# A change to a kernel

A Trainium2 kernel in Tile. Each change is traced through the code before it is run; then its result is given, and at the end why.

## The inputs

From the reference program:

~~~python
D_MODEL = 2048
BATCH = 1
SEQ = 256
DEPTH = 1
MIX_WIDTH = D_MODEL
ATTN_WIDTH = MIX_WIDTH // 2
CONV_WIDTH = MIX_WIDTH - ATTN_WIDTH
DIFF_HEAD_DIM = 64
DIFF_V_DIM = 2 * DIFF_HEAD_DIM
N_DIFF_HEADS = ATTN_WIDTH // DIFF_V_DIM
IN_COLS = 3 * ATTN_WIDTH + 2 * CONV_WIDTH
CONV_KERNEL = 31
D_FF = 5632
ROPE_THETA = 10000.0
Q_BLOCK = 128
RMS_EPS = 1e-6
LN_EPS = 1e-5
FFN_RESIDUAL_WEIGHT = 0.5
N_MOD = 9
POS_OFFSET_MAX = 1024
kernel_name = 'hybrid_diffattn_conformer_macaron_block'
_drawn_inputs = setup_inputs
def setup_inputs(seed: int = 0) -> dict:
    key = jax.random.key(seed)
    ks = jax.random.split(key, 32)
    f32 = jnp.float32
    D, F, L = D_MODEL, D_FF, DEPTH
    def nrm(k, shape, s):
        return jax.random.normal(k, shape, f32) * s
    gate_offset = jnp.repeat(jnp.tile(jnp.array([0.0, 0.0, 1.0], f32), 3), D)
    positions = (jnp.arange(SEQ, dtype=jnp.int32)[None, :]
                 + jax.random.randint(ks[2], (BATCH, 1), 0, POS_OFFSET_MAX, dtype=jnp.int32))
    return {
        'x': nrm(ks[0], (BATCH, SEQ, D), 1.0),
        'c': nrm(ks[1], (BATCH, D), 1.0),
        'positions': positions,
        'w_ada': nrm(ks[3], (L, D, N_MOD * D), 0.1 * D ** -0.5),
        'b_ada': nrm(ks[4], (L, N_MOD * D), 0.02) + gate_offset,
        'ffn1_norm': 1.0 + nrm(ks[5], (L, D), 0.02),
        'ffn1_w_gu': nrm(ks[6], (L, D, 2 * F), D ** -0.5),
        'ffn1_w_down': nrm(ks[7], (L, F, D), F ** -0.5),
        'mix_norm': 1.0 + nrm(ks[8], (L, D), 0.02),
        'w_in': nrm(ks[9], (L, D, IN_COLS), D ** -0.5),
        'q_norm': 1.0 + nrm(ks[10], (L, DIFF_HEAD_DIM), 0.02),
        'k_norm': 1.0 + nrm(ks[11], (L, DIFF_HEAD_DIM), 0.02),
        'lambda_q1': nrm(ks[12], (L, DIFF_HEAD_DIM), 0.1),
        'lambda_k1': nrm(ks[13], (L, DIFF_HEAD_DIM), 0.1),
        'lambda_q2': nrm(ks[14], (L, DIFF_HEAD_DIM), 0.1),
        'lambda_k2': nrm(ks[15], (L, DIFF_HEAD_DIM), 0.1),
        'subln': 1.0 + nrm(ks[16], (L, DIFF_V_DIM), 0.02),
        'conv_w': nrm(ks[17], (L, CONV_KERNEL, CONV_WIDTH), CONV_KERNEL ** -0.5),
        'conv_b': nrm(ks[18], (L, CONV_WIDTH), 0.02),
        'conv_ln_g': 1.0 + nrm(ks[19], (L, CONV_WIDTH), 0.02),
        'conv_ln_b': nrm(ks[20], (L, CONV_WIDTH), 0.02),
        'w_out': nrm(ks[21], (L, MIX_WIDTH, D), MIX_WIDTH ** -0.5),
        'ffn2_norm': 1.0 + nrm(ks[22], (L, D), 0.02),
        'ffn2_w_gu': nrm(ks[23], (L, D, 2 * F), D ** -0.5),
        'ffn2_w_down': nrm(ks[24], (L, F, D), F ** -0.5),
    }
def setup_inputs(seed=0):
    import zlib
    import numpy as np
    out = dict(_drawn_inputs(seed))
    spreads = {}
    factors = {'ffn1_norm': 5.569,
     'mix_norm': 3.45,
     'q_norm': 6.116,
     'k_norm': 6.576,
     'lambda_q2': 200.0,
     'subln': 155.055,
     'conv_b': 14.206,
     'conv_ln_g': 179.092,
     'conv_ln_b': 186.564,
     'ffn2_norm': 29.802,
     'lambda_q1': 3.284}
    for name, (base, spread) in spreads.items():
        noise = np.random.default_rng([zlib.crc32(name.encode()), seed]).standard_normal(out[name].shape)
        drawn = base * np.exp(spread * noise) if base else spread * noise
        out[name] = __import__('jax').numpy.asarray(drawn.astype(out[name].dtype))
    for name, factor in factors.items():
        out[name] = (out[name] * factor).astype(out[name].dtype)
    return out
~~~

## The kernel

This version passes the check below.

~~~python
from collections import deque
from contextlib import ExitStack, nullcontext
import numpy as np
import concourse.bass as bass
import concourse.tile as tile
from concourse import mybir
from concourse._compat import with_exitstack
F32 = mybir.dt.float32
F32R = mybir.dt.float32r
BF16 = mybir.dt.bfloat16
I32 = mybir.dt.int32
AF = mybir.ActivationFunctionType
ALU = mybir.AluOpType
AX = mybir.AxisListType
P = 128
D = 2048
S = 256
NT = 2
KT = 16
F = 5632
NCH = 22
NFT = 44
H = 8
DH = 64
CK = 31
UNITS = 3
ADA_OUT = 0.8
PRE = 3
DVE_COLS = 4
TAPS = 7
RMS_EPS = 1e-6
LN_EPS = 1e-5
LAM_INIT = 0.8 - 0.6 * float(np.exp(-0.3 * 0))
NEG = -1e30
_COLS = {}
def _cols():
    pos = 0
    for name, n in (("bada", 144), ("n1", 16), ("nm", 16), ("n2", 16), ("convw", 8 * CK), ("convb", 8),
                    ("lng", 8), ("lnb", 8), ("subln", 1), ("qn", DH), ("kn", DH), ("lam", 4 * DH),
                    ("inv", 32), ("ident", P), ("mask", P)):
        _COLS[name] = (pos, n)
        pos += n
    return pos
NCOLS = _cols()
@with_exitstack
def block_kernel(ctx: ExitStack, tc: tile.TileContext, x_in, c_in, pos_in, w_ada, small, w_gu1, w_dn1,
                 w_in, w_out, w_gu2, w_dn2, out):
    nc = tc.nc
    const = ctx.enter_context(tc.tile_pool(name="const", bufs=1))
    blkp = ctx.enter_context(tc.tile_pool(name="blkp", bufs=32))
    rawp = ctx.enter_context(tc.tile_pool(name="rawp", bufs=4))
    whp = ctx.enter_context(tc.tile_pool(name="whp", bufs=4))
    wlp = ctx.enter_context(tc.tile_pool(name="wlp", bufs=4))
    tmpp = ctx.enter_context(tc.tile_pool(name="tmpp", bufs=6))
    smp = ctx.enter_context(tc.tile_pool(name="smp", bufs=8))
    dramp = ctx.enter_context(tc.tile_pool(name="dramp", bufs=1, space=bass.MemoryType.DRAM))
    accp = ctx.enter_context(tc.tile_pool(name="accp", bufs=6, space=bass.MemoryType.PSUM))
    tpp = ctx.enter_context(tc.tile_pool(name="tpp", bufs=2, space=bass.MemoryType.PSUM))
    uid = [0]
    def nm(s):
        uid[0] += 1
        return f"{s}_{uid[0]}"
    def blk(shape, dtype=F32):
        return blkp.tile(shape, dtype, tag="blk", name=nm("blk"))
    def tmp(shape, dtype=F32):
        return tmpp.tile(shape, dtype, tag="tmp", name=nm("tmp"))
    def sm(shape, tag="sm"):
        return smp.tile(shape, F32, tag=tag, name=nm(tag))
    def acc_tile(shape=(P, 512)):
        return accp.tile(list(shape), F32, tag="acc", name=nm("acc"))
    def tp_tile(shape=(P, 512)):
        return tpp.tile(list(shape), F32, tag="tp", name=nm("tp"))
    c_bc = const.tile([P, D], F32, name="c_bc")
    c_row = [blk([1, 1024]) for _ in range(2)]
    ones_r = tmp([1, P])
    nc.gpsimd.memset(ones_r, 1.0)
    for i in range(2):
        nc.sync.dma_start(out=c_row[i], in_=c_in[:, i * 1024:(i + 1) * 1024])
        for j in range(2):
            pc = acc_tile()
            nc.tensor.matmul(pc, ones_r, c_row[i][:, j * 512:(j + 1) * 512], start=True, stop=True)
            o = (2 * i + j) * 512
            nc.scalar.activation(out=c_bc[:, o:o + 512], in_=pc, func=AF.Silu)
    cst = const.tile([P, NCOLS], F32, name="cst")
    pos_i = const.tile([P, NT], I32, name="pos_i")
    def col(name):
        p0, n = _COLS[name]
        return cst[:, p0:p0 + n]
    ident = col("ident")
    identb = const.tile([P, P], BF16, name="identb")
    maskb = const.tile([P, P], BF16, name="maskb")
    half = const.tile([P, 8], F32, name="half")
    nc.gpsimd.memset(half, -0.5)
    def rstd_of(ss, n, count, eps):
        nc.vector.tensor_scalar(out=ss, in0=ss, scalar1=1.0 / count, scalar2=eps, op0=ALU.mult, op1=ALU.add)
        nc.gpsimd.tensor_tensor(out=ss, in0=ss, in1=half[:, :n], op=ALU.pow)
    bg = deque()
    def fill(n):
        while n > 0 and bg:
            bg.popleft()()
            n -= 1
    def drain():
        while bg:
            bg.popleft()()
    ada_cols = {}
    def ada(j):
        g = j // 8
        if j % 8 == 0:
            ada_cols[g] = const.tile([P, 8], F32, name=f"ada{g}")
        raw = rawp.tile([P, D], F32, tag="raw", name=nm("raw"))
        nc.sync.dma_start(out=raw, in_=w_ada[j])
        nc.vector.tensor_tensor_reduce(out=raw, in0=raw, in1=c_bc, scale=1.0, scalar=0.0, op0=ALU.mult,
                                       op1=ALU.add, accum_out=ada_cols[g][:, j % 8:j % 8 + 1])
        if j % 2 == 1:
            p0, o = _COLS["bada"][0] + j - 1, j % 8 - 1
            nc.vector.tensor_add(out=ada_cols[g][:, o:o + 2], in0=ada_cols[g][:, o:o + 2], in1=cst[:, p0:p0 + 2])
    ada_next = [0]
    credit = [0.0]
    def ada_until(j):
        while ada_next[0] < j:
            ada(ada_next[0])
            ada_next[0] += 1
    def ada_share(r, limit):
        credit[0] += r
        while credit[0] >= 1.0:
            credit[0] -= 1.0
            if ada_next[0] < limit:
                ada(ada_next[0])
                ada_next[0] += 1
    mods = {}
    scales = const.tile([P, 3 * KT], F32, name="scales")
    def modulation(base, k, norm):
        if (base, k) not in mods:
            j = base + 2 * k
            a = ada_cols[j // 8]
            G = scales[:, base // 3 + k:base // 3 + k + 1]
            nc.vector.scalar_tensor_tensor(out=G, in0=a[:, j % 8:j % 8 + 1], scalar=1.0, in1=col(norm)[:, k:k + 1],
                                           op0=ALU.add, op1=ALU.mult)
            mods[base, k] = (G, a[:, j % 8 + 1:j % 8 + 2])
        return mods[base, k]
    def gate(base, scale):
        g = sm([P, KT], "gate")
        for i in range(2):
            nc.vector.tensor_scalar(out=g[:, 8 * i:8 * i + 8], in0=ada_cols[base // 8 + i], scalar1=scale,
                                    scalar2=None, op0=ALU.mult)
        tp = tp_tile()
        nc.tensor.transpose(tp[:KT, :P], g, ident)
        row = tmp([KT, P])
        nc.scalar.copy(out=row, in_=tp[:KT, :P])
        line = dramp.tile([KT, P], F32, name=nm("gate_line"))
        nc.sync.dma_start(out=line, in_=row)
        res = []
        for pr in range(2):
            b = blk([P, 2, 512])
            src = line[8 * pr:8 * pr + 8, :].rearrange("k p -> (k p)").partition_broadcast(P)
            nc.sync.dma_start(out=b.rearrange("p a b -> p (a b)"), in_=src)
            res += [b[:, 0, :], b[:, 1, :]]
        return res
    def w_tile(src, held=False):
        raw = rawp.tile([P, 4, 512], F32, tag="raw", name=nm("raw"))
        nc.sync.dma_start(out=raw, in_=src.rearrange("p (k n) -> p k n", k=4))
        parts = []
        for h in range(2):
            hi = blk([P, 2, 512], F32R) if held else whp.tile([P, 2, 512], F32R, tag="whi", name=nm("whi"))
            nc.scalar.copy(out=hi, in_=raw[:, 2 * h:2 * h + 2, :])
            lo = blk([P, 2, 512], F32R) if held else wlp.tile([P, 2, 512], F32R, tag="wlo", name=nm("wlo"))
            nc.vector.tensor_sub(out=lo, in0=raw[:, 2 * h:2 * h + 2, :], in1=hi.bitcast(F32))
            parts.append((hi, lo))
        return lambda j: (parts[j // 2][0][:, j % 2, :], parts[j // 2][1][:, j % 2, :])
    def mm3(acc, a, w, start, stop):
        ah, al = a
        wh, wl = w
        nc.tensor.matmul(acc, ah, wh, start=start, stop=False)
        nc.tensor.matmul(acc, ah, wl, start=False, stop=False)
        nc.tensor.matmul(acc, al, wh, start=False, stop=stop)
    def mm_tile(accs, w, act, k0, start, stop, ts=(0, 1)):
        for j in range(4):
            for t in ts:
                mm3(accs[t], act(k0 + j, t), w(j), start and j == 0, stop and j == 3)
    def split_from_psum(tp, hi, lo):
        nc.scalar.copy(out=hi, in_=tp)
        nc.vector.tensor_sub(out=lo, in0=tp, in1=hi.bitcast(F32))
    x = []
    def square_sum(n, t, dst, vec=False):
        q = tmp([P, 512])
        if vec:
            nc.vector.tensor_tensor_reduce(out=q, in0=x[n][:, t, :], in1=x[n][:, t, :], scale=1.0, scalar=0.0,
                                           op0=ALU.mult, op1=ALU.add, accum_out=dst[:, t, n:n + 1])
            return
        nc.scalar.activation(out=q, in_=x[n][:, t, :], func=AF.Square, accum_out=dst[:, t, n:n + 1])
    class Norm:
        def __init__(self, base, norm, ss_, dve_cols=2):
            self.base, self.norm, self.ss, self.dve_cols = base, norm, ss_, dve_cols
            self.r = [None] * NT
            self.hh, self.hl = [None] * 4, [None] * 4
            self.done = set()
        def rstd(self, t):
            r = sm([P, 1], "rstd")
            nc.vector.tensor_reduce(out=r, in_=self.ss[:, t, :], axis=AX.X, op=ALU.add)
            rstd_of(r, 1, D, RMS_EPS)
            self.r[t] = r
        def begin(self, kb, t, vec):
            if self.r[t] is None:
                self.rstd(t)
            if self.hh[kb] is None:
                self.hh[kb], self.hl[kb] = blk([P, 4, S], F32R), blk([P, 4, S], F32R)
            xn = tmp([P, 512])
            if vec:
                nc.vector.tensor_scalar(out=xn, in0=x[kb][:, t, :], scalar1=self.r[t], scalar2=None, op0=ALU.mult)
            else:
                nc.scalar.activation(out=xn, in_=x[kb][:, t, :], func=AF.Identity, scale=self.r[t])
            tp = tp_tile((P, 4, P))
            for j in range(4):
                nc.tensor.transpose(tp[:, j, :], xn[:, j * P:(j + 1) * P], ident)
            return tp, tmp([P, 4, P])
        def tile(self, st_, kb, t, j):
            tp, hf = st_
            G, SH = modulation(self.base, 4 * kb + j, self.norm)
            hi = self.hh[kb][:, j, t * P:(t + 1) * P]
            nc.vector.tensor_scalar(out=hf[:, j, :], in0=tp[:, j, :], scalar1=G, scalar2=SH, op0=ALU.mult,
                                    op1=ALU.add)
            nc.scalar.copy(out=hi, in_=hf[:, j, :])
            self.last = nc.vector.tensor_sub(out=self.hl[kb][:, j, t * P:(t + 1) * P], in0=hf[:, j, :],
                                             in1=hi.bitcast(F32))
        def piece(self, kb, t, fine=False):
            if (kb, t) in self.done:
                return
            self.done.add((kb, t))
            st_ = self.begin(kb, t, fine)
            if fine:
                for j in range(4):
                    self.tile(st_, kb, t, j)
                return
            tp, hf = st_
            hi = self.hh[kb][:, :, t * P:(t + 1) * P]
            lo = self.hl[kb][:, :, t * P:(t + 1) * P]
            for j in range(4):
                G, SH = modulation(self.base, 4 * kb + j, self.norm)
                if j < self.dve_cols:
                    nc.vector.tensor_scalar(out=hf[:, j, :], in0=tp[:, j, :], scalar1=G, scalar2=SH, op0=ALU.mult,
                                            op1=ALU.add)
                else:
                    nc.scalar.activation(out=hf[:, j, :], in_=tp[:, j, :], func=AF.Identity, scale=G, bias=SH)
            nc.scalar.copy(out=hi, in_=hf)
            nc.vector.tensor_sub(out=lo, in0=hf, in1=hi.bitcast(F32))
        def act(self, k, t):
            sl_ = (slice(None), k % 4, slice(t * P, (t + 1) * P))
            return self.hh[k // 4][sl_], self.hl[k // 4][sl_]
    HOLD = 3
    HOLD_DN = 2
    def ffn(st, w_gu, w_dn, gate_base, ada_a, ada_b, nxt, n_a2):
        base = st.base
        act = st.act
        parts = [None] * NCH
        last_part = [None]
        def stage_a(c, w, accs, ts):
            mm_tile(accs, w, act, 0, True, True, ts)
            if parts[c] is None:
                parts[c] = blk([P, NT, 512])
            for t in ts:
                last_part[0] = nc.scalar.copy(out=parts[c][:, t, :], in_=accs[t])
        def pieces(after=None):
            for kb in range(1, 4 if after else 3):
                if ada_next[0] >= base + 8 * kb + 8:
                    with tc.issue_after(after.ins) if after else nullcontext():
                        for t in range(NT):
                            st.piece(kb, t)
        if not st.done:
            sts = [st.begin(0, t, True) for t in range(NT)]
            accs, ws = [[acc_tile() for _ in range(NT)] for _ in range(3)], []
            for j in range(4):
                ada_until(base + 2 * j + 2)
                if j < 3:
                    ws.append(w_tile(w_gu[j, 0], True))
                for t in range(NT):
                    st.done.add((0, t))
                    st.tile(sts[t], 0, t, j)
            for j in range(4):
                for c in range(3):
                    for t in range(NT):
                        mm3(accs[c][t], act(j, t), ws[c](j), j == 0, j == 3)
            for c in range(3):
                parts[c] = blk([P, NT, 512])
                for t in range(NT):
                    nc.scalar.copy(out=parts[c][:, t, :], in_=accs[c][t])
        else:
            first = [(c, w_tile(w_gu[c, 0], c > 0), [acc_tile() for _ in range(NT)]) for c in range(3)]
            for t in range(NT):
                for c, w, accs in first:
                    stage_a(c, w, accs, (t,))
            with tc.issue_after(st.last.ins):
                ada_share(ada_a[0] * 3, ada_a[1])
        for c in range(3, NCH):
            w = w_tile(w_gu[c, 0])
            stage_a(c, w, [acc_tile() for _ in range(NT)], (0, 1))
            ada_share(ada_a[0], ada_a[1])
            pieces()
        start_of = [1] * NCH
        for c in range(3, 3 + n_a2):
            ada_until(base + 16)
            pieces(last_part[0])
            w = w_tile(w_gu[c, 1])
            accs = [acc_tile() for _ in range(NT)]
            mm_tile(accs, w, act, 4, True, True)
            for t in range(NT):
                nc.vector.tensor_add(out=parts[c][:, t, :], in0=accs[t], in1=parts[c][:, t, :])
            ada_share(ada_a[0], ada_a[1])
            start_of[c] = 2
        aT = [None] * NCH
        def finish(c, accs):
            p = parts[c]
            tp = tp_tile((P, 2, S))
            for t in range(NT):
                nc.vector.tensor_add(out=p[:, t, :], in0=accs[t], in1=p[:, t, :])
                nc.scalar.activation(out=p[:, t, :256], in_=p[:, t, :256], func=AF.Silu)
                nc.vector.tensor_mul(out=p[:, t, 256:], in0=p[:, t, :256], in1=p[:, t, 256:])
                for i in range(2):
                    nc.tensor.transpose(tp[:, i, t * P:(t + 1) * P], p[:, t, 256 + i * P:256 + (i + 1) * P], ident)
            a = blk([P, 2, 2, S], F32R)
            split_from_psum(tp, a[:, 0], a[:, 1])
            aT[c] = a
        groups = [[0, 1, 2]] + [[c] for c in range(3, NCH)]
        pend = []
        for g in groups:
            accs = {c: [acc_tile() for _ in range(NT)] for c in g}
            for pc in range(start_of[g[0]], 4):
                ada_until(base + 8 * pc + 8)
                pieces(last_part[0])
                for c in g:
                    w = w_tile(w_gu[c, pc])
                    mm_tile(accs[c], w, act, 4 * pc, pc == start_of[c], pc == 3)
                    if len(g) > 1:
                        ada_share(ada_a[0], ada_a[1])
                        pieces(last_part[0])
                    else:
                        ada_share(ada_b[0], ada_b[1])
                    if pc == start_of[c]:
                        while pend:
                            finish(*pend.pop(0))
            for c in g:
                pend.append((c, accs[c]))
        def a_act(k, t):
            a = aT[k // 2]
            return a[:, 0, k % 2, t * P:(t + 1) * P], a[:, 1, k % 2, t * P:(t + 1) * P]
        gbc = None
        def evac(n, accs, ts=(0, 1)):
            for t in ts:
                m = tmp([P, 512])
                nc.vector.tensor_mul(out=m, in0=accs[t], in1=gbc[n])
                nc.vector.tensor_add(out=x[n][:, t, :], in0=x[n][:, t, :], in1=m)
                if nxt is None:
                    nc.sync.dma_start(out=out[t * P:(t + 1) * P, n * 512:(n + 1) * 512], in_=x[n][:, t, :])
                else:
                    square_sum(n, t, nxt.ss)
        prev = None
        for n in range(4):
            accs = [acc_tile() for _ in range(NT)]
            held = []
            for pc in range(11):
                hold = n == 3 and pc >= 11 - HOLD_DN
                w = w_tile(w_dn[n, pc], hold and pc == 10)
                ada_share(ada_b[0], ada_b[1])
                if hold:
                    held.append((pc, w))
                    continue
                mm_tile(accs, w, a_act, 4 * pc, pc == 0, pc == 10)
                if pc == 0:
                    while pend:
                        finish(*pend.pop(0))
                    if prev is not None:
                        evac(*prev)
                        prev = None
                if n == 0 and pc == 6 and nxt is norm_m:
                    attention_constants()
                if n == 0 and pc == 2:
                    ada_until(gate_base + 16)
                    gbc = gate(gate_base, 0.5)
            if held:
                if nxt is not None:
                    ada_until(nxt.base + 32)
                for t in range(NT):
                    for pc, w in held:
                        mm_tile(accs, w, a_act, 4 * pc, pc == 0, pc == 10, (t,))
                    evac(n, accs, (t,))
                    if nxt is not None:
                        nxt.piece(0, t, True)
            prev = (n, accs)
    gcs = {}
    nlam = const.tile([P, 1], F32, name="nlam")
    sl = const.tile([P, 1], F32, name="sl")
    lsum = const.tile([P, 2], F32, name="lsum")
    def attention_constants():
        nc.vector.tensor_copy(out=identb, in_=ident)
        nc.vector.tensor_copy(out=maskb, in_=col("mask"))
        pos_f = const.tile([P, NT], F32, name="pos_f")
        nc.vector.tensor_copy(out=pos_f, in_=pos_i)
        ang = const.tile([P, NT, 32], F32, name="ang")
        for t in range(NT):
            nc.vector.tensor_scalar(out=ang[:, t, :], in0=col("inv"), scalar1=pos_f[:, t:t + 1], scalar2=None,
                                    op0=ALU.mult)
        trig = tmp([P, 2, NT, 32])
        two_pi = 2.0 * np.pi
        pieces, rest = [], two_pi
        for bits in (5, 13, 21):
            v = float(np.floor(rest * 2.0 ** bits) / 2.0 ** bits)
            pieces.append(v)
            rest -= v
        pieces.append(float(np.float32(rest)))
        magic = 1.5 * 2.0 ** 23
        for i, (quarter, shift) in enumerate(((0.25, np.pi / 2), (0.0, 0.0))):
            kq = tmp([P, NT, 32])
            nc.vector.tensor_scalar(out=kq, in0=ang, scalar1=1.0 / two_pi, scalar2=quarter, op0=ALU.mult, op1=ALU.add)
            nc.vector.tensor_scalar(out=kq, in0=kq, scalar1=magic, scalar2=None, op0=ALU.add)
            nc.vector.tensor_scalar(out=kq, in0=kq, scalar1=-magic, scalar2=None, op0=ALU.add)
            r = trig[:, i]
            src = ang
            for v in pieces:
                nc.vector.scalar_tensor_tensor(out=r, in0=kq, scalar=-v, in1=src, op0=ALU.mult, op1=ALU.add)
                src = r
            if shift:
                nc.vector.tensor_scalar(out=r, in0=r, scalar1=shift, scalar2=None, op0=ALU.add)
            nc.vector.tensor_scalar(out=r, in0=r, scalar1=3.1415925, scalar2=-3.1415925, op0=ALU.min, op1=ALU.max)
        nc.scalar.activation(out=trig, in_=trig, func=AF.Sin)
        for name, sc in (("qn", 0.125), ("kn", 1.0)):
            g = col(name)
            gc = const.tile([P, NT, DH], F32, name=f"gc_{name}")
            gs = const.tile([P, NT, DH], F32, name=f"gs_{name}")
            for t in range(NT):
                for h2 in range(2):
                    o = slice(32 * h2, 32 * h2 + 32)
                    r = slice(32 - 32 * h2, 64 - 32 * h2)
                    nc.vector.scalar_tensor_tensor(out=gc[:, t, o], in0=trig[:, 0, t, :], scalar=sc, in1=g[:, o],
                                                   op0=ALU.mult, op1=ALU.mult)
                    nc.vector.scalar_tensor_tensor(out=gs[:, t, o], in0=trig[:, 1, t, :], scalar=sc if h2 else -sc,
                                                   in1=g[:, r], op0=ALU.mult, op1=ALU.mult)
            gcs[name] = (gc, gs)
        lam_p = col("lam")
        for i in range(2):
            lt = tmp([P, DH])
            nc.vector.tensor_tensor_reduce(out=lt, in0=lam_p[:, 2 * i * DH:(2 * i + 1) * DH],
                                           in1=lam_p[:, (2 * i + 1) * DH:(2 * i + 2) * DH], scale=1.0, scalar=0.0,
                                           op0=ALU.mult, op1=ALU.add, accum_out=lsum[:, i:i + 1])
        nc.vector.tensor_scalar(out=sl, in0=col("subln"), scalar1=1.0 - LAM_INIT, scalar2=None, op0=ALU.mult)
    norm1 = Norm(0, "n1", sm([P, NT, 4], "ss"))
    norm_m = Norm(48, "nm", sm([P, NT, 4], "ss"), DVE_COLS)
    norm2 = Norm(96, "n2", sm([P, NT, 4], "ss"))
    for n in range(4):
        b = blk([P, NT, 512])
        nc.sync.dma_start(out=b, in_=x_in[:, n * 512:(n + 1) * 512].rearrange("(t p) n -> p t n", p=P))
        x.append(b)
        for t in range(NT):
            square_sum(n, t, norm1.ss, t == 1)
    nc.sync.dma_start(out=cst, in_=small)
    nc.sync.dma_start(out=pos_i, in_=pos_in)
    ffn(norm1, w_gu1, w_dn1, 32, (0.78, 32), (0.67, 96), norm_m, 5)
    st = norm_m
    act = st.act
    upad = [None] * 4
    ytile = [blk([P, 4, S]) for _ in range(2)]
    def conv_tap(cc, i, j):
        ct = 2 * cc + i
        y = ytile[ct // 4][:, ct % 4, :]
        p0 = _COLS["convw"][0] + ct * CK + j
        w = cst[:, p0:p0 + 1]
        u = upad[cc][:, i, j:j + S]
        if j == 0:
            b0 = _COLS["convb"][0] + ct
            nc.scalar.activation(out=y, in_=u, func=AF.Identity, scale=w, bias=cst[:, b0:b0 + 1])
        else:
            nc.vector.scalar_tensor_tensor(out=y, in0=u, scalar=w, in1=y, op0=ALU.mult, op1=ALU.add)
    def conv_chunk(cc, accs):
        tp = tp_tile((P, 2, S))
        for t in range(NT):
            sg = tmp([P, 256])
            nc.scalar.activation(out=sg, in_=accs[t][:, 256:], func=AF.Sigmoid)
            u = tmp([P, 256])
            nc.vector.tensor_mul(out=u, in0=accs[t][:, :256], in1=sg)
            for i in range(2):
                nc.tensor.transpose(tp[:, i, t * P:(t + 1) * P], u[:, i * P:(i + 1) * P], ident)
        ub = blk([P, 2, S + CK - 1])
        nc.gpsimd.memset(ub[:, :, :CK - 1], 0.0)
        nc.scalar.copy(out=ub[:, :, CK - 1:], in_=tp)
        upad[cc] = ub
        for j in range(CK):
            for i in range(2):
                bg.append(lambda i=i, j=j: conv_tap(cc, i, j))
    qT, kz, vv, rq_of = {}, {}, {}, {}
    def qk_chunk(name, g, accs):
        gc, gs = gcs["qn" if name == "q" else "kn"]
        if name == "q":
            dst = blk([P, 4, S])
            qT[g] = dst
        else:
            dst = [blk([P, 4, S]) for _ in range(2)]
            nc.gpsimd.memset(dst[0][DH:, :, :], 0.0)
            nc.gpsimd.memset(dst[1][:DH, :, :], 0.0)
            kz[g] = dst
        for t in range(NT):
            a3 = accs[t].rearrange("p (h d) -> p h d", d=DH)
            sq = tmp([P, 8, DH])
            rs = sm([P, 8], "rs8")
            for i in range(8):
                nc.scalar.activation(out=sq[:, i, :], in_=a3[:, i, :], func=AF.Square, accum_out=rs[:, i:i + 1])
            rstd_of(rs, 8, DH, RMS_EPS)
            if name == "q":
                rq_of[g, t] = rs
            A = tmp([P, 8, DH])
            nc.vector.tensor_mul(out=A, in0=a3, in1=gc[:, t, :].unsqueeze(1).to_broadcast([P, 8, DH]))
            B = tmp([P, 8, DH])
            for h2 in range(2):
                o = slice(32 * h2, 32 * h2 + 32)
                r = slice(32 - 32 * h2, 64 - 32 * h2)
                nc.vector.tensor_mul(out=B[:, :, o], in0=a3[:, :, r],
                                     in1=gs[:, t, o].unsqueeze(1).to_broadcast([P, 8, 32]))
            nc.vector.tensor_add(out=A, in0=A, in1=B)
            if name == "k":
                for i in range(8):
                    nc.scalar.activation(out=A[:, i, :], in_=A[:, i, :], func=AF.Identity, scale=rs[:, i:i + 1])
            tp = tp_tile((P, 4, P))
            Af = A.rearrange("p h d -> p (h d)")
            for i in range(4):
                nc.tensor.transpose(tp[:, i, :], Af[:, i * P:(i + 1) * P], ident)
            ts = slice(t * P, (t + 1) * P)
            if name == "q":
                nc.scalar.copy(out=dst[:, :, ts], in_=tp)
            else:
                nc.scalar.copy(out=dst[0][:DH, :, ts], in_=tp[:DH])
                nc.scalar.copy(out=dst[1][DH:, :, ts], in_=tp[DH:])
    def v_chunk(g, accs):
        v = blk([P, NT, 512])
        for t in range(NT):
            nc.scalar.copy(out=v[:, t, :], in_=accs[t])
        vv[g] = v
    mh, ml = [None] * 4, [None] * 4
    avs = {}
    aTs_of = {}
    def attn_probs(g, qb, hh_):
        nk = qb + 1
        sc = acc_tile((P, 2, S))
        for m in range(2):
            for kb in range(nk):
                o = sc[:, m, kb * P:(kb + 1) * P]
                nc.tensor.matmul(o, qT[g][:, hh_, qb * P:(qb + 1) * P], kz[g][m][:, hh_, kb * P:(kb + 1) * P],
                                 start=True, stop=kb != qb)
                if kb == qb:
                    nc.tensor.matmul(o, identb, maskb, start=False, stop=True)
        nmax = sm([P, 2], "nmax")
        nc.vector.tensor_reduce(out=nmax, in_=sc[:, :, :nk * P], axis=AX.X, op=ALU.max, negate=True)
        rq = rq_of[g, qb][:, 2 * hh_:2 * hh_ + 2]
        nc.vector.tensor_mul(out=nmax, in0=nmax, in1=rq)
        pr = tmp([P, 2, S])
        sums = sm([P, 2], "sums")
        for m in range(2):
            nc.scalar.activation(out=pr[:, m, :nk * P], in_=sc[:, m, :nk * P], func=AF.Exp, bias=nmax[:, m:m + 1],
                                 scale=rq[:, m:m + 1], accum_out=sums[:, m:m + 1])
        nc.vector.reciprocal(out=sums, in_=sums)
        nc.vector.tensor_mul(out=sums[:, 1:2], in0=sums[:, 1:2], in1=nlam)
        nc.scalar.activation(out=pr[:, 1, :nk * P], in_=pr[:, 1, :nk * P], func=AF.Identity, scale=sums[:, 1:2])
        nc.vector.scalar_tensor_tensor(out=pr[:, 0, :nk * P], in0=pr[:, 0, :nk * P], scalar=sums[:, 0:1],
                                       in1=pr[:, 1, :nk * P], op0=ALU.mult, op1=ALU.add)
        tp = tp_tile((P, 2, P))
        for kb in range(nk):
            nc.tensor.transpose(tp[:, kb, :], pr[:, 0, kb * P:(kb + 1) * P], ident)
        if hh_ == 0:
            aTs_of[g, qb] = blk([P, 4, 2, P])
        nc.scalar.copy(out=aTs_of[g, qb][:, hh_, :nk, :], in_=tp[:, :nk, :])
    def attn_av(g, qb, hh_):
        nk = qb + 1
        aTs = aTs_of[g, qb][:, hh_]
        if hh_ == 0:
            avs[(g, qb)] = acc_tile((P, 4, P))
        av = avs[(g, qb)]
        for kb in range(nk):
            nc.tensor.matmul(av[:, hh_, :], aTs[:, kb, :], vv[g][:, kb, hh_ * P:(hh_ + 1) * P],
                             start=kb == 0, stop=kb == nk - 1)
        if hh_ == 3:
            sq = tmp([P, 4, P])
            rs = sm([P, 4], "rs4")
            for i in range(4):
                nc.scalar.activation(out=sq[:, i, :], in_=av[:, i, :], func=AF.Square, accum_out=rs[:, i:i + 1])
            rstd_of(rs, 4, 2 * DH, RMS_EPS)
            on = tmp([P, 4, P])
            for i in range(4):
                nc.scalar.activation(out=on[:, i, :], in_=av[:, i, :], func=AF.Identity, scale=rs[:, i:i + 1])
            tp2 = tp_tile((P, 4, P))
            for i in range(4):
                nc.tensor.transpose(tp2[:, i, :], on[:, i, :], ident)
            if mh[g] is None:
                mh[g], ml[g] = blk([P, 4, S], F32R), blk([P, 4, S], F32R)
            ts = slice(qb * P, (qb + 1) * P)
            hi = mh[g][:, :, ts]
            nc.scalar.activation(out=hi, in_=tp2, func=AF.Identity, scale=sl)
            nc.vector.scalar_tensor_tensor(out=ml[g][:, :, ts], in0=tp2, scalar=sl, in1=hi.bitcast(F32),
                                           op0=ALU.mult, op1=ALU.subtract)
    def conv_ln():
        ones = tmp([P, 1])
        nc.gpsimd.memset(ones, 1.0 / 1024.0)
        def channel_mean(src):
            m = tp_tile((P, NT))
            for t in range(NT):
                for ct in range(8):
                    nc.tensor.matmul(m[:, t:t + 1], src[ct // 4][:, ct % 4, t * P:(t + 1) * P], ones,
                                     start=ct == 0, stop=ct == 7)
            return m
        def spread(v):
            r = tp_tile((P, S))
            for t in range(NT):
                nc.tensor.transpose(r[:, t * P:(t + 1) * P], v[:, t:t + 1].to_broadcast([P, P]), ident)
            return r
        mv = sm([P, NT], "rv")
        nc.vector.tensor_copy(out=mv, in_=channel_mean(ytile))
        mean = spread(mv)
        sqs = []
        for b in range(2):
            nc.vector.tensor_sub(out=ytile[b], in0=ytile[b], in1=mean.unsqueeze(1).to_broadcast([P, 4, S]))
            q = blk([P, 4, S])
            nc.scalar.activation(out=q, in_=ytile[b], func=AF.Square)
            sqs.append(q)
        rv = sm([P, NT], "rv")
        nc.vector.tensor_scalar(out=rv, in0=channel_mean(sqs), scalar1=LN_EPS, scalar2=None, op0=ALU.add)
        nc.gpsimd.tensor_tensor(out=rv, in0=rv, in1=half[:, :NT], op=ALU.pow)
        rs = spread(rv)
        for b in range(2):
            nc.vector.tensor_mul(out=ytile[b], in0=ytile[b], in1=rs.unsqueeze(1).to_broadcast([P, 4, S]))
            g0, b0 = _COLS["lng"][0] + 4 * b, _COLS["lnb"][0] + 4 * b
            for i in range(4):
                nc.scalar.activation(out=ytile[b][:, i, :], in_=ytile[b][:, i, :], func=AF.Silu,
                                     scale=cst[:, g0 + i:g0 + i + 1], bias=cst[:, b0 + i:b0 + i + 1])
            mh[2 + b], ml[2 + b] = blk([P, 4, S], F32R), blk([P, 4, S], F32R)
            nc.scalar.copy(out=mh[2 + b], in_=ytile[b])
            nc.vector.tensor_sub(out=ml[2 + b], in0=ytile[b], in1=mh[2 + b].bitcast(F32))
    kinds = [("q", 0), ("k", 0), ("q", 1), ("k", 1), ("v", 0), ("v", 1)]
    probs, avq = deque(), deque()
    def finish_mix(ci, accs):
        if ci < 4:
            conv_chunk(ci, accs)
            return
        kind, g = kinds[ci - 4]
        if kind == "v":
            v_chunk(g, accs)
            avq.extend((g, qb, h_) for qb in range(2) for h_ in range(4))
        else:
            qk_chunk(kind, g, accs)
            if kind == "k":
                if g == 0:
                    nc.scalar.activation(out=lsum, in_=lsum, func=AF.Exp)
                    nc.vector.tensor_sub(out=nlam, in0=lsum[:, 1:2], in1=lsum[:, 0:1])
                    nc.vector.tensor_scalar(out=nlam, in0=nlam, scalar1=-LAM_INIT, scalar2=None, op0=ALU.add)
                probs.extend((g, qb, h_) for qb in range(2) for h_ in range(4))
    pend = []
    first = [(c, w_tile(w_in[c, 0], c > 0), [acc_tile() for _ in range(NT)]) for c in range(HOLD)]
    for t in range(NT):
        for c, w, accs in first:
            mm_tile(accs, w, act, 0, True, False, (t,))
    for ci in range(10):
        p0 = 1 if ci < HOLD else 0
        accs = first[ci][2] if ci < HOLD else [acc_tile() for _ in range(NT)]
        for pc in range(p0, 4):
            for t in range(NT):
                st.piece(pc, t)
            w = w_tile(w_in[ci, pc], ci == 0 and pc <= PRE)
            mm_tile(accs, w, act, 4 * pc, pc == 0, pc == 3)
            if pc == p0:
                while pend:
                    finish_mix(*pend.pop(0))
            fill(TAPS)
            for _ in range(UNITS):
                if probs:
                    attn_probs(*probs.popleft())
                if avq:
                    attn_av(*avq.popleft())
        pend.append((ci, accs))
    while pend:
        finish_mix(*pend.pop(0))
    while probs:
        attn_probs(*probs.popleft())
    drain()
    while avq:
        attn_av(*avq.popleft())
    conv_ln()
    gbc = gate(80, 1.0)
    def m_act(k, t):
        return mh[k // 4][:, k % 4, t * P:(t + 1) * P], ml[k // 4][:, k % 4, t * P:(t + 1) * P]
    def evac_out(n, accs, ts=(0, 1)):
        for t in ts:
            m = tmp([P, 512])
            nc.vector.tensor_mul(out=m, in0=accs[t], in1=gbc[n])
            nc.vector.tensor_add(out=x[n][:, t, :], in0=x[n][:, t, :], in1=m)
            square_sum(n, t, norm2.ss)
    accs = {}
    def out_tile(n, pc, start, stop, held=False):
        w = w_tile(w_out[n, pc], held)
        if start:
            accs[n] = [acc_tile() for _ in range(NT)]
        if held:
            return w
        mm_tile(accs[n], w, m_act, 4 * pc, start, stop)
        ada_share(ADA_OUT, 112)
    for pc in range(4):
        for n in range(3):
            out_tile(n, pc, pc == 0, pc == 3)
    held = []
    out_tile(3, 0, True, False)
    for pc in range(1, 4):
        held.append((pc, out_tile(3, pc, False, False, True)))
    for n in range(3):
        evac_out(n, accs[n])
    ada_until(104)
    for t in range(NT):
        for pc, w in held:
            mm_tile(accs[3], w, m_act, 4 * pc, False, pc == 3, (t,))
        evac_out(3, accs[3], (t,))
        norm2.piece(0, t, True)
    ffn(norm2, w_gu2, w_dn2, 128, (0.78, 128), (0.5, 144), None, 3)
def _f(a):
    return np.ascontiguousarray(a)
def _layout(inputs):
    g = {k: np.asarray(v) for k, v in inputs.items()}
    def cols(v, n):
        return v.reshape(n, P).T
    order = []
    for sh, sc, gt in ((0, 1, 2), (3, 4, 5), (6, 7, 8)):
        for k in range(KT):
            order += [(sc, k), (sh, k)]
        order += [(gt, k) for k in range(KT)]
    rows = [m * KT + k for m, k in order]
    w_ada = g["w_ada"][0].T.reshape(144, P, D)[rows]
    b_ada = g["b_ada"][0].reshape(144, P)[rows].T
    def rep(v):
        return np.broadcast_to(v.reshape(1, -1), (P, v.size))
    inv = (10000.0 ** (-np.arange(0, DH, 2, dtype=np.float64) / DH)).astype(np.float32)
    mask = np.where(np.arange(P)[None, :] <= np.arange(P)[:, None], 0.0, NEG).astype(np.float32)
    conv_w = g["conv_w"][0].T.reshape(8, P, CK).transpose(1, 0, 2).reshape(P, 8 * CK)
    parts = {
        "bada": b_ada, "n1": cols(g["ffn1_norm"][0], 16), "nm": cols(g["mix_norm"][0], 16),
        "n2": cols(g["ffn2_norm"][0], 16), "convw": conv_w, "convb": cols(g["conv_b"][0], 8),
        "lng": cols(g["conv_ln_g"][0], 8), "lnb": cols(g["conv_ln_b"][0], 8), "subln": cols(g["subln"][0], 1),
        "qn": rep(g["q_norm"][0]), "kn": rep(g["k_norm"][0]),
        "lam": rep(np.concatenate([g["lambda_q1"][0], g["lambda_k1"][0], g["lambda_q2"][0], g["lambda_k2"][0]])),
        "inv": rep(inv), "ident": np.eye(P, dtype=np.float32), "mask": mask,
    }
    small = np.concatenate([parts[n] for n in _COLS], axis=1)
    def tiles(w, cols_list):
        k = w.shape[0]
        w4 = w.reshape(k // 512, 4, P, -1)
        res = np.empty((len(cols_list), k // 512, P, 4, 512), w.dtype)
        for i, cl in enumerate(cols_list):
            o = 0
            for a, b in cl:
                res[i, :, :, :, o:o + b - a] = w4[..., a:b].transpose(0, 2, 1, 3)
                o += b - a
        return res.reshape(len(cols_list), k // 512, P, 2048)
    gu = [[(256 * c, 256 * c + 256), (F + 256 * c, F + 256 * c + 256)] for c in range(NCH)]
    dn = [[(512 * n, 512 * n + 512)] for n in range(4)]
    wi = [[(3072 + 256 * c, 3328 + 256 * c), (4096 + 256 * c, 4352 + 256 * c)] for c in range(4)]
    for m, hg in ((0, 0), (1, 0), (0, 1), (1, 1), (2, 0), (2, 1)):
        wi.append([(1024 * m + 512 * hg, 1024 * m + 512 * hg + 512)])
    return {
        "x": _f(g["x"][0]), "c": _f(g["c"]), "positions": _f(g["positions"][0].reshape(NT, P).T),
        "w_ada": _f(w_ada), "small": _f(small),
        "w_gu1": tiles(g["ffn1_w_gu"][0], gu), "w_dn1": tiles(g["ffn1_w_down"][0], dn),
        "w_in": tiles(g["w_in"][0], wi), "w_out": tiles(g["w_out"][0], dn),
        "w_gu2": tiles(g["ffn2_w_gu"][0], gu), "w_dn2": tiles(g["ffn2_w_down"][0], dn),
    }
def kernel(**inputs):
    import concourse.bacc as bacc
    from concourse.bass_utils import run_bass_kernel_spmd
    nc = bacc.Bacc("TRN2", target_bir_lowering=False, num_devices=1, dynamic_dma_scratch_size=1024)
    arrays, args = {}, []
    for name, a in _layout(inputs).items():
        arrays[f"in_{name}_dram"] = a
        args.append(nc.dram_tensor(f"in_{name}_dram", a.shape, mybir.dt.from_np(a.dtype), kind="ExternalInput").ap())
    o = nc.dram_tensor("out_0_dram", (S, D), F32, kind="ExternalOutput").ap()
    with tile.TileContext(nc) as tc:
        block_kernel(tc, *args, o)
    r = run_bass_kernel_spmd(nc, [arrays], core_ids=[0])
    return r.results[0]["out_0_dram"].reshape(1, S, D)
~~~

## The check

Each version is built for the chip and then run in the instruction-level simulator with its race detector on. The run must end, and the outputs must be finite and agree with the reference within bounds. A version can fail by a data race, a semaphore race, a deadlock, NaN or inf, wrong values, a read of memory that it has not written, or a refusal by the build. The simulator fills memory that was never written with NaN and refuses most reads of bytes that still belong to an earlier tile. Tile gives a tile its slot at its first write; tiles of one tag take their slots in the order in which the code first writes them, while other ready work may be reordered; a deadlock over slots is found when the kernel is built. The race detector takes semaphore waits and drains, with what follows from them, as order. Queue order serves between TensorE's matmuls and transposes, except in the row-tile case below; on another engine it does not order a compute instruction's write after an earlier compute instruction's read, whatever the distance. It also counts as data races, when nothing orders them, two engines on one PSUM bank and 32-partition quadrant, reads included; two matmuls from different row tiles of one tiling mode into one bank and quadrant; and two Pool instructions in which different Q7 cores both read or both write the same 16 partitions, the cores being counted from each operand's start partition. A wait on an engine's compute instruction covers its earlier compute instructions. Most reads of SBUF or PSUM bytes last written under another tensor's name are refused, padding included.

## Change 1, to the kernel above

~~~diff
--- before.py
+++ after.py
@@ -27,6 +27,9 @@
 ADA_OUT = 0.8
 PRE = 3
 DVE_COLS = 4
+EARLY = 3
+AHEAD = 2
+EXT = (1,) * 3 + (2,) * 4 + (3,) * 6
 TAPS = 7
 RMS_EPS = 1e-6
 LN_EPS = 1e-5
@@ -35,9 +38,9 @@
 _COLS = {}
 def _cols():
     pos = 0
-    for name, n in (("bada", 144), ("n1", 16), ("nm", 16), ("n2", 16), ("convw", 8 * CK), ("convb", 8),
-                    ("lng", 8), ("lnb", 8), ("subln", 1), ("qn", DH), ("kn", DH), ("lam", 4 * DH),
-                    ("inv", 32), ("ident", P), ("mask", P)):
+    for name, n in (("bada", 144), ("ident", P), ("n1", 16), ("nm", 16), ("n2", 16), ("convw", 8 * CK),
+                    ("convb", 8), ("lng", 8), ("lnb", 8), ("subln", 1), ("qn", DH), ("kn", DH), ("lam", 4 * DH),
+                    ("inv", 32), ("mask", P)):
         _COLS[name] = (pos, n)
         pos += n
     return pos
@@ -156,27 +159,31 @@
             nc.sync.dma_start(out=b.rearrange("p a b -> p (a b)"), in_=src)
             res += [b[:, 0, :], b[:, 1, :]]
         return res
-    def w_tile(src, held=False):
-        raw = rawp.tile([P, 4, 512], F32, tag="raw", name=nm("raw"))
-        nc.sync.dma_start(out=raw, in_=src.rearrange("p (k n) -> p k n", k=4))
-        parts = []
-        for h in range(2):
+    w_dma = [None]
+    def w_tile(src, held=False, ks=(0, 4)):
+        k0, n = ks[0], ks[1] - ks[0]
+        raw = blk([P, 2, 512]) if held and n <= 2 else rawp.tile([P, 4, 512], F32, tag="raw", name=nm("raw"))
+        w_dma[0] = nc.sync.dma_start(out=raw[:, :n, :], in_=src.rearrange("p (k n) -> p k n", k=4)[:, k0:k0 + n, :])
+        views = {}
+        for h in range(0, n, 2):
+            m = min(2, n - h)
             hi = blk([P, 2, 512], F32R) if held else whp.tile([P, 2, 512], F32R, tag="whi", name=nm("whi"))
-            nc.scalar.copy(out=hi, in_=raw[:, 2 * h:2 * h + 2, :])
+            nc.scalar.copy(out=hi[:, :m, :], in_=raw[:, h:h + m, :])
             lo = blk([P, 2, 512], F32R) if held else wlp.tile([P, 2, 512], F32R, tag="wlo", name=nm("wlo"))
-            nc.vector.tensor_sub(out=lo, in0=raw[:, 2 * h:2 * h + 2, :], in1=hi.bitcast(F32))
-            parts.append((hi, lo))
-        return lambda j: (parts[j // 2][0][:, j % 2, :], parts[j // 2][1][:, j % 2, :])
+            nc.vector.tensor_sub(out=lo[:, :m, :], in0=raw[:, h:h + m, :], in1=hi[:, :m, :].bitcast(F32))
+            for j in range(m):
+                views[k0 + h + j] = (hi[:, j, :], lo[:, j, :])
+        return lambda j: views[j]
     def mm3(acc, a, w, start, stop):
         ah, al = a
         wh, wl = w
         nc.tensor.matmul(acc, ah, wh, start=start, stop=False)
         nc.tensor.matmul(acc, ah, wl, start=False, stop=False)
         nc.tensor.matmul(acc, al, wh, start=False, stop=stop)
-    def mm_tile(accs, w, act, k0, start, stop, ts=(0, 1)):
-        for j in range(4):
+    def mm_tile(accs, w, act, k0, start, stop, ts=(0, 1), ks=(0, 4)):
+        for j in range(*ks):
             for t in ts:
-                mm3(accs[t], act(k0 + j, t), w(j), start and j == 0, stop and j == 3)
+                mm3(accs[t], act(k0 + j, t), w(j), start and j == ks[0], stop and j == ks[1] - 1)
     def split_from_psum(tp, hi, lo):
         nc.scalar.copy(out=hi, in_=tp)
         nc.vector.tensor_sub(out=lo, in0=tp, in1=hi.bitcast(F32))
@@ -253,36 +260,40 @@
         act = st.act
         parts = [None] * NCH
         last_part = [None]
-        def stage_a(c, w, accs, ts):
-            mm_tile(accs, w, act, 0, True, True, ts)
+        def stage_a(c, w, accs, ts, n=4):
+            mm_tile(accs, w, act, 0, True, True, ts, (0, n))
             if parts[c] is None:
                 parts[c] = blk([P, NT, 512])
             for t in ts:
                 last_part[0] = nc.scalar.copy(out=parts[c][:, t, :], in_=accs[t])
         def pieces(after=None):
-            for kb in range(1, 4 if after else 3):
+            for kb in range(1, 4 if after and not any(e < 4 for e in ext) else 3):
                 if ada_next[0] >= base + 8 * kb + 8:
                     with tc.issue_after(after.ins) if after else nullcontext():
                         for t in range(NT):
                             st.piece(kb, t)
+        begun = 4 * bool(st.done)
+        ext = [4] * NCH
         if not st.done:
             sts = [st.begin(0, t, True) for t in range(NT)]
-            accs, ws = [[acc_tile() for _ in range(NT)] for _ in range(3)], []
-            for j in range(4):
-                ada_until(base + 2 * j + 2)
-                if j < 3:
-                    ws.append(w_tile(w_gu[j, 0], True))
-                for t in range(NT):
-                    st.done.add((0, t))
-                    st.tile(sts[t], 0, t, j)
-            for j in range(4):
-                for c in range(3):
-                    for t in range(NT):
-                        mm3(accs[c][t], act(j, t), ws[c](j), j == 0, j == 3)
-            for c in range(3):
-                parts[c] = blk([P, NT, 512])
-                for t in range(NT):
-                    nc.scalar.copy(out=parts[c][:, t, :], in_=accs[c][t])
+            ws = []
+            for c in range(NCH + AHEAD):
+                if c < NCH:
+                    ext[c] = EXT[c] if c < len(EXT) else 4
+                    while begun < ext[c]:
+                        with tc.issue_after(w_dma[0].ins) if c else nullcontext():
+                            ada_until(base + 2 * begun + 2)
+                        for t in range(NT):
+                            st.done.add((0, t))
+                            st.tile(sts[t], 0, t, begun)
+                        begun += 1
+                    ws.append(w_tile(w_gu[c, 0], c < EARLY, (0, ext[c])))
+                    with tc.issue_after(w_dma[0].ins):
+                        ada_share(ada_a[0] * ext[c] / 4, ada_a[1])
+                if c >= AHEAD:
+                    cc = c - AHEAD
+                    stage_a(cc, ws[cc], [acc_tile() for _ in range(NT)], (0, 1), ext[cc])
+                    pieces()
         else:
             first = [(c, w_tile(w_gu[c, 0], c > 0), [acc_tile() for _ in range(NT)]) for c in range(3)]
             for t in range(NT):
@@ -290,18 +301,28 @@
                     stage_a(c, w, accs, (t,))
             with tc.issue_after(st.last.ins):
                 ada_share(ada_a[0] * 3, ada_a[1])
-        for c in range(3, NCH):
-            w = w_tile(w_gu[c, 0])
-            stage_a(c, w, [acc_tile() for _ in range(NT)], (0, 1))
-            ada_share(ada_a[0], ada_a[1])
-            pieces()
-        start_of = [1] * NCH
+            for c in range(3, NCH):
+                w = w_tile(w_gu[c, 0])
+                stage_a(c, w, [acc_tile() for _ in range(NT)], (0, 1))
+                ada_share(ada_a[0], ada_a[1])
+                pieces()
+        def segments(c, first, last):
+            left = [(0, (ext[c], 4))] if first == 0 and ext[c] < 4 else []
+            return left + [(pc, (0, 4)) for pc in range(max(first, 1), last)]
+        start_of = [0] * NCH
         for c in range(3, 3 + n_a2):
             ada_until(base + 16)
+            if nxt is norm_m and c == 3:
+                with tc.issue_after(w_dma[0].ins):
+                    nc.sync.dma_start(out=cst[:, first_cols:], in_=small[:, first_cols:])
+                    nc.sync.dma_start(out=pos_i, in_=pos_in)
             pieces(last_part[0])
-            w = w_tile(w_gu[c, 1])
             accs = [acc_tile() for _ in range(NT)]
-            mm_tile(accs, w, act, 4, True, True)
+            seg = segments(c, 0, 2)
+            for i, (pc, ks) in enumerate(seg):
+                w = w_tile(w_gu[c, pc], False, ks)
+                mm_tile(accs, w, act, 4 * pc, i == 0, i == len(seg) - 1, (0, 1), ks)
+            ext[c] = 4
             for t in range(NT):
                 nc.vector.tensor_add(out=parts[c][:, t, :], in0=accs[t], in1=parts[c][:, t, :])
             ada_share(ada_a[0], ada_a[1])
@@ -323,18 +344,20 @@
         pend = []
         for g in groups:
             accs = {c: [acc_tile() for _ in range(NT)] for c in g}
-            for pc in range(start_of[g[0]], 4):
+            assert len({ext[c] for c in g}) == 1 and all(ext[c] == 4 for c in range(g[-1] + 1, NCH))
+            for i, (pc, ks) in enumerate(segments(g[0], start_of[g[0]], 4)):
                 ada_until(base + 8 * pc + 8)
                 pieces(last_part[0])
                 for c in g:
-                    w = w_tile(w_gu[c, pc])
-                    mm_tile(accs[c], w, act, 4 * pc, pc == start_of[c], pc == 3)
+                    w = w_tile(w_gu[c, pc], False, ks)
+                    mm_tile(accs[c], w, act, 4 * pc, i == 0, pc == 3, (0, 1), ks)
+                    ext[c] = 4
                     if len(g) > 1:
                         ada_share(ada_a[0], ada_a[1])
                         pieces(last_part[0])
                     else:
                         ada_share(ada_b[0], ada_b[1])
-                    if pc == start_of[c]:
+                    if i == 0:
                         while pend:
                             finish(*pend.pop(0))
             for c in g:
@@ -450,9 +473,9 @@
         x.append(b)
         for t in range(NT):
             square_sum(n, t, norm1.ss, t == 1)
-    nc.sync.dma_start(out=cst, in_=small)
-    nc.sync.dma_start(out=pos_i, in_=pos_in)
-    ffn(norm1, w_gu1, w_dn1, 32, (0.78, 32), (0.67, 96), norm_m, 5)
+    first_cols = _COLS["nm"][0]
+    nc.sync.dma_start(out=cst[:, :first_cols], in_=small[:, :first_cols])
+    ffn(norm1, w_gu1, w_dn1, 32, (0.78, 32), (0.67, 96), norm_m, 10)
     st = norm_m
     act = st.act
     upad = [None] * 4
~~~

### Trace

1. The hunks, in order.
- Constants EARLY, AHEAD and a 13-entry EXT.
- `_cols`: `ident` moves behind `bada`.
- `w_tile`/`mm_tile` gain `ks`; a held tile of at most 2 k-blocks takes `raw` from tag "blk" instead of "raw"; `w_dma` keeps the last weight DMA.
- ffn start: `ext`, `begun`, chunks 0..21 issued, 0..12 of them with partial depth, and the weights two chunks ahead; tags blk, raw, whi, wlo, acc, tp, tmp.
- The loop over 3..21 moves into the `else`; `segments`, `start_of=[0]`, and the late load of `cst` and `pos_i`.
- Group loop by segments, with an assert.
- `cst` is first loaded only up to `first_cols`; n_a2 goes from 5 to 10.

2. Columns. `first_cols = _COLS["nm"][0]` = 144+128+16 = 288, so the first DMA brings bada, ident and n1. Does anything read past 288 before the rest is loaded? `ada` reads bada; `modulation` of norm1 reads n1; transposes read ident. The rest goes in at `c == 3` of the second stage when `nxt is norm_m`. Its readers are `attention_constants` (down projection, n=0, pc=6), the mix norm ("nm", at n=3), the conv taps, `conv_ln` and norm2, all later in code and tied to the DMA by Tile. The host packs `small` with `for n in _COLS`, so the order agrees. `first_cols` is bound before `ffn` is called. Closed.

3. `w_tile` views. ks=(0,1): n=1, m=1, views[0]. ks=(0,3): m=2 then 1, views 0,1,2. ks=(1,4): n=3, views 1,2 and 3. ks=(2,4): views 2,3. ks=(3,4): view 3. `mm_tile` runs `range(*ks)`, so it reads exactly these keys. Are unwritten parts of hi or lo read? `hi[:, :m, :]` is written and only j<m is published. The blk raw is [P,2,512] and only n≤2 is put there. Default calls give views 0..3 as before. The bitcast of a sliced tile is a form the kernel already uses on `hi.bitcast(F32)` in `attn_av`. Closed.

4. New loop, first trips. c=0: ext 1; `ada_until(2)`, tiles j=0 of both t, held weight. c=1: held weight. c=2: held weight, then `stage_a(0)`. c=3: ext 2, `ada_until(4)`, tile j=1, then `stage_a(1)`. c=7: ext 3; c=13: ext 4, `begun` reaches 4. c=22, 23 only run stage_a(20), (21). Each `stage_a(cc)` uses j<ext[cc], whose tiles were issued by trip cc. Start is at j=0 and stop at n-1, so every group is closed in its own acc bank.

5. Do `begin`'s two tp tiles, now held until c=13, block a piece? tp has 2 slots, both kept by `sts` until tile j=3. `pieces()` needs `ada_next >= 16` for kb=1. Credit adds 0.195 for c=0..2, 0.39 for 3..6, 0.585 for 7..12. `ada_next` is 2, then 4 at c=3, 5 at c=4, 6 at c=6, 7 at c=8, 8 at c=10, 9 at c=11 with 0.655 left after c=12. So kb=1 cannot fire before c=13; with 0.78 per trip it reaches 16 at c=21. No other tp use lies between. The two `hf` tmp tiles leave 4 of 6 slots. Closed by those counts.

6. whi/wlo: 4 slots each. For c≥15, ws[c-2], ws[c-1], ws[c] want 6. Is that a cycle? The hi of ws[c] waits for the release of ws[c-2], by the matmuls of `stage_a(c-2)`, which stand later in code. Those need ws[c-2], the kb=0 tiles and acc slots freed by copies of stage_a(c-5); 6 acc slots hold three chunks. None of these needs a whi or wlo slot taken at or after ws[c], and the copies into `parts` take blk, whose earlier takers are c<3 held tiles only. Other ready work may overtake the waiting copy, so the matmuls run and free the slots. raw: w_tile's raw waits only on hi/lo, ada's on the reduction. The edges of `issue_after(w_dma[0].ins)` hold only later sync DMAs behind an earlier one, in the order of the code. No cycle.

7. blk, 32 slots. Early: x 4 + kb0 2 + held 3×3=9 = 15, plus parts 0..2. The held hi and lo tiles are last read by stage_a(0..2), the held raw ones by the `tensor_sub` in `w_tile`. End of stage A: x 4 + parts 22 + kb0 2 + kb1 2 = 30; kb2 makes 32 exactly. kb3 would make 34 unless kb0 is dead. kb0 now lives on, because chunks 0..12 still owe left-over columns. Does kb3 ever come before kb0's last read? `range(1, 4 if after and not any(e < 4 for e in ext) else 3)` keeps kb3 out. The second stage sets ext to 4 for c=3..12; ext[0..2] stays 1 until segment (0,(1,4)) of the group [0,1,2]. The `pieces` after c=2's `mm_tile` is the first with all 4, and that matmul is kb0's last reader. So kb0's two slots pass to kb3: x 4 + 22 + 6 = 32. `finish` then frees each part by its transposes before aT takes a slot. Closed.

8. Second stage, c=3: `segments(3,0,2)` = [(0,(2,4)),(1,(0,4))]; start at i=0, j=2; stop at i=1, j=3. c=12: [(0,(3,4)),(1,(0,4))]. Then parts gains the sum once and start_of=2, so the group runs pc 2, 3. c=13..21: start_of 0 and ext 4 gives pc 1..3. Group [0,1,2]: (0,(1,4)),1,2,3; the list is built before ext is overwritten; start at i=0, stop at pc=3. Every k of 16 is summed exactly once per chunk: for c=0, 1+3+12. The assert sees {1} and then fours; later groups see 4. `accs` stay open in distinct banks.

9. ada parity. `ada_until(base + 2*begun + 2)` ends on even counts or beyond, so the bias add for columns 2·begun and 2·begun+1 is issued before `modulation` reads them. For the pieces: 16 after stage A, about 24 after ten chunks, and `ada_until(base+32)` at pc=3 guarantees kb3 before its matmuls. kb2 is due at pc=2 through `ada_until(24)`. Closed.

10. ffn2: `st.done` is filled, so `begun`=4, ext stays 4, the old first part and the 3..21 loop run in the `else`; segments give [(1,..)] for the second stage and 1..3 or 2..3 in the groups, as earlier. `nxt` is None there, so no second cst DMA. kb3 is permitted after stage A, when kb0 is dead. Closed.

11. Races and legality. Writing hh[0] block j=1 while matmuls read block j=0 touches disjoint bytes, and Tile tracks accesses. DVE reads of the tp banks meet no PE write, since the transposes precede them and the slots are not reused before c=13. The new operands are SBUF copies, DMAs and matmuls of 512 columns, within the one-bank rule of the Trainium skill's PSUM page.

12. Forecast: no fault was found. The riskiest new access is kb3's first write into slots that kb0 held, closed by the `any(e < 4 for e in ext)` gate. A remaining doubt is whether the builder handles the weights requested two ahead with 4 slots; step 6 finds no cycle.

Verdict before the run: it passes the check (chance of passing: 86 in 100).

### Result

The version read memory that it had not written, or went out of bounds.

~~~text
RuntimeError: Attempt to read data for sbuf tensor ada11_5512 (id: 886) accessed memory that's partially uninitialized
~~~

## Trying a fix

The message names `ada11`, the columns 88 to 95 that `gate(80, 1.0)` reads as `ada_cols[base // 8 + 1]`; 5512 and 886 only identify the tensor. After group [0,1,2], `ada_next` is 32, with credit 0.835 (29.835 accumulated). Raising `n_a2` to 10 leaves 10·2 + 9·3 = 47 single-chunk shares instead of 5·2 + 14·3 = 52. With the 44 down shares, 91·0.67 = 60.97, so 61 columns follow and `ada_next` stops at 93. Columns 93 to 95 are unwritten and column 92 lacks its bias. Before, 96·0.67 = 64.32 reached 96. The mix makes no `ada` call before this gate. The repair must guarantee 96 columns there; a guard does so whatever the counts. The other gate and the norms have theirs.

~~~diff
--- before.py
+++ after.py
@@ -702,4 +702,5 @@
         attn_av(*avq.popleft())
     conv_ln()
+    ada_until(96)
     gbc = gate(80, 1.0)
     def m_act(k, t):
~~~

`ada_until(96)` issues columns 93, 94 and 95 before the gate reads them; the odd ones add the bias to 92 through 95. The three extra `raw` tiles come between the `w_in` and `w_out` tiles and wait only on earlier users, so no slot cycle is seen. No new storage is needed. The projection then starts from 96 columns, as in the passing kernel. The remaining risk is a fault in the second ffn, which the first run may not have reached. Chance of passing: 90 in 100.

The patched version passed the check.

The run confirms that 96 products before `gate(80, 1.0)` end the unwritten read, and that no later fault stops the check; the patched version was not run on a chip. The patch cures the fault and keeps the whole change. It gives up the overlap of products 93 to 95 with the first `ffn`, where a rate of 0.7 in `ada_b` would keep them (0.835 + 91·0.7 = 64.535, against the 64 needed). An `ada_until(base + 16)` inside `gate` would guard both calls.

## Why change 1 failed

The rule that decides the case comes from the stated check: memory must be written before it is read. Tile orders a read behind the writes that the code has issued, but it does not issue a missing one. Before the change no guard stood here; the number of `ada_share` calls alone brought the counter to its limit in time.

By the code, a chip would use stale SBUF bytes in the mixer's gate, so it would be harmed (not run).

The trace in hindsight. Step 9 went wrong. It tested the counter only against `modulation` and the pieces of the first norm, then closed; the reader `gbc = gate(80, 1.0)` was never visited. Step 8 had the consequence in hand: `start_of` is 2 for c=8 to 12 as well, one segment and one `ada_share` call fewer for each. The old margin was thin: the credit of 0.74 left after the group [0,1,2] plus 64.32 gave 65.06 against the 64 needed, and `ada_until(nxt.base + 32)` guarantees only 80. The five lost calls cost 3.35, so the multiplication would have shown the shortfall before the run.

Step 6 starts its count of six too late: `EXT` is 3 from c=7, and three blocks already take two whi and two wlo tiles, so six are wanted already from c=9. Its conclusion that there is no deadlock stands, since both versions were built and ran. Step 6 is also wrong that the earlier takers of blk are the held tiles of c<3 only: x, kb0 and the earlier parts hold slots too, and kb1 takes two before parts 20 and 21. Step 7 counts these slots, and they stay within 32. The credits in step 5 hold, with 16 reached at c=21.

To carry over. When a change removes trips from a loop that also paces background work by a fractional credit, recompute the total against every later reader that has no explicit "compute until" call of its own.
